# A change to a kernel

A Trainium2 kernel in Tile. Each change is traced through the code before it is run; then its result is given, and at the end why.

## The inputs

From the reference program:

~~~python
D_MODEL = 1024
BATCH = 1
SEQ = 512
DEPTH = 4
N_MIXERS = 3
N_A = (DEPTH + 2) // 3
N_B = (DEPTH + 1) // 3
N_C = DEPTH // 3
ROPE_THETA = 10000.0
RMS_EPS = 1e-6
NEG_INF = -1e30
ADA_INIT_STD = 0.02
MLA_HEADS = 8
MLA_NOPE = 128
MLA_ROPE = 64
MLA_V = 128
MLA_Q_LORA = 256
MLA_KV_LORA = 128
MLA_BLOCK_Q = 128
MLA_WIDTH = MLA_HEADS * MLA_V
MLA_IN = MLA_Q_LORA + MLA_KV_LORA + MLA_ROPE + MLA_WIDTH
SWA_HEADS = 16
SWA_KV_HEADS = 2
SWA_HEAD_DIM = 64
SWA_WINDOW = 128
SWA_BLOCK_Q = 128
SWA_WIDTH = SWA_HEADS * SWA_HEAD_DIM
SWA_KV_W = SWA_KV_HEADS * SWA_HEAD_DIM
SWA_IN = SWA_WIDTH + 2 * SWA_KV_W + SWA_WIDTH
NSA_HEADS = 16
NSA_KV_HEADS = 4
NSA_HEAD_DIM = 64
NSA_CMP_BLOCK = 32
NSA_CMP_STRIDE = 16
NSA_CMP_HIDDEN = 128
NSA_SEL_BLOCK = 64
NSA_N_SELECT = 16
NSA_WINDOW = 512
NSA_BLOCK_Q = 64
NSA_FORCE_BONUS = 1e4
NSA_WIDTH = NSA_HEADS * NSA_HEAD_DIM
NSA_KV_W = NSA_KV_HEADS * NSA_HEAD_DIM
NSA_IN = NSA_WIDTH + 6 * NSA_KV_W + 3 * NSA_HEADS + NSA_WIDTH
~~~

The reference program's inputs, by name, type and shape:

~~~text
x: float32 [1, 512, 1024]
c: float32 [1, 1024]
positions: int32 [1, 512]
norm_g: float32 [4, 1024]
ada_w: float32 [4, 1024, 3072]
ada_b: float32 [4, 3072]
mla_w_in: float32 [2, 1024, 1472]
mla_q_norm_g: float32 [2, 256]
mla_kv_norm_g: float32 [2, 128]
mla_w_q_b: float32 [2, 256, 1536]
mla_w_kv_b: float32 [2, 128, 2048]
mla_w_out: float32 [2, 1024, 1024]
swa_w_in: float32 [1, 1024, 2304]
swa_sinks: float32 [1, 16]
swa_w_out: float32 [1, 1024, 1024]
nsa_w_in: float32 [1, 1024, 3632]
nsa_cmp_pos: float32 [1, 32, 64]
nsa_w_cmp_k1: float32 [1, 2048, 128]
nsa_w_cmp_k2: float32 [1, 128, 64]
nsa_w_cmp_v1: float32 [1, 2048, 128]
nsa_w_cmp_v2: float32 [1, 128, 64]
nsa_w_out: float32 [1, 1024, 1024]
final_norm_g: float32 [1024]
~~~

## The kernel

This version passes the check below. Parts that the changes do not touch are left out, as marked.

~~~python
from collections import deque
from contextlib import ExitStack
import numpy as np
import concourse.bass as bass
import concourse.tile as tile
from concourse import mybir
F32 = mybir.dt.float32
F32R = mybir.dt.float32r
I32 = mybir.dt.int32
AF = mybir.ActivationFunctionType
OP = mybir.AluOpType
PSUM = bass.MemoryType.PSUM
DEPTH = 4
D = 1024
S = 512
P = 128
NT = S // P
KT = D // P
EPS = 1e-6
NEG = -1e30
MLA_IN = 1472
SWA_IN = 2304
NSA_IN = 3632
WB = 8
BANKS = ((2, 3, 2, 1), (2, 3, 2, 1), (2, 3, 2, 1))
RB = 5
PE_ADA = {0: 2}
ACT_K = (1, 3, 5, 6, 7)
INV_FREQ_BITS = [
# ... lines 30 to 33 left out
def _two_pi_parts():
    rest, parts = 6.283185307179586, []
    for bits in (7, 9, 9, 20):
        m, e = np.frexp(rest)
        q = np.ldexp(np.round(np.ldexp(m, bits)), int(e) - bits)
        parts.append(float(q))
        rest -= q
    return parts
def dr(ap, off, dims):
    return bass.AP(tensor=ap.tensor, offset=ap.offset + off, ap=[list(d) for d in dims])
class K:
    def __init__(self, ctx, tc, A, out, layers=DEPTH):
        self.ctx, self.tc, self.nc, self.A, self.out = ctx, tc, tc.nc, A, out
        self.layers = layers
        self.fill, self.mods = deque(), deque()
        self.run()
    def split_dve(self, hi, lo, src):
        self.nc.scalar.activation(hi, src, AF.Copy)
        self.nc.vector.tensor_sub(lo, src, hi.bitcast(F32))
    def mm3(self, out, ah, al, bh, bl, start, stop):
        mm = self.nc.tensor.matmul
        mm(out, ah, bh, start=start, stop=False, skip_group_check=True)
        mm(out, ah, bl, start=False, stop=False, skip_group_check=True)
        mm(out, al, bh, start=False, stop=stop, skip_group_check=True)
    def rsqrt(self, half, n, y):
        nc = self.nc
        nc.vector.tensor_scalar(y.bitcast(I32), half.bitcast(I32), -0.5, 1593268703.0 - 2.0 ** 31, op0=OP.mult, op1=OP.add)
        t = self.small.tile([P, n], F32, name="rs_t", tag=f"rs_t{n}")
        for _ in range(3):
            if n == 1:
                nc.vector.scalar_tensor_tensor(t, y, half, y, op0=OP.mult, op1=OP.mult)
                nc.vector.tensor_scalar(y, t, -1.5, y, op0=OP.add, op1=OP.mult)
            else:
                nc.vector.tensor_mul(t, y, y)
                nc.vector.tensor_mul(t, t, half)
                nc.vector.scalar_tensor_tensor(y, t, -1.5, y, op0=OP.add, op1=OP.mult)
    def wpiece(self, src, off, dims, shape, parts=None, into=None):
        nc = self.nc
        if into is None:
            wh = self.stream.tile([P] + shape, F32R, name="wh", tag="wh", bufs=WB)
            wl = self.stream.tile([P] + shape, F32R, name="wl", tag="wl", bufs=WB)
        else:
            wh, wl = into
        raw = self.stream.tile([P] + shape, F32, name="raw", tag="raw", bufs=RB)
        if parts is None:
            nc.sync.dma_start(raw, dr(src, off, dims))
        else:
            for view, o, d in parts(raw):
                nc.sync.dma_start(view, dr(src, o, d))
        nc.scalar.activation(wh, raw, AF.Copy)
        nc.gpsimd.tensor_sub(wl, raw, wh.bitcast(F32))
        return wh, wl
    def wchunk(self, src, ncol, c0, n, into=None):
        r = []
        nk = 512 // n
        for k0 in range(0, KT, nk):
            wh, wl = self.wpiece(src, k0 * P * ncol + c0, [[ncol, P], [P * ncol, nk], [1, n]], [nk, n],
                                 into=into and [t[:, k0:k0 + nk, :] for t in into])
            r += [(wh[:, k, :], wl[:, k, :]) for k in range(nk)]
        return r
    def pump(self, cost):
        self.credit += cost
        while self.fill and self.credit > 0:
            c, f = self.fill.popleft()
            f()
            self.credit -= c
    def pump_all(self):
        while self.fill:
            self.fill.popleft()[1]()
        self.credit = 0
    def mods_after(self, tile):
        self.condl = tile
        self.nc.vector.tensor_copy(tile[:, :KT], self.cond)
    def mod_steps(self, n):
        for _ in range(n):
            if self.mods:
                self.mods.popleft()()
    def proj_tm(self, i, w, n):
        ps = self.mmp.tile([P, 512], F32, name="mm")
        t = slice(i * P, (i + 1) * P)
        for k in range(KT):
            self.mm3(ps[:, :n], self.hTh[:, k, t], self.hTl[:, k, t], w[k][0], w[k][1], k == 0, k == KT - 1)
        return ps
    def transpose(self, out, in_):
        k = in_.shape[0]
        self.nc.tensor.transpose(out, in_, self.ident[:k, :k])
    def rope_parts(self, ps, H, i):
        nc = self.nc
        a = self.work.tile([P, H, 64], F32, name="rope_a", tag="rope_a", bufs=2)
        b = self.work.tile([P, H, 64], F32, name="rope_b", tag="rope_b", bufs=2)
        nc.vector.tensor_mul(a, ps, self.cos2[:, i, None, :].to_broadcast([P, H, 64]))
        for t in range(2):
            sn = self.sin2[:, i, None, t * 32:(t + 1) * 32].to_broadcast([P, H, 32])
            nc.vector.tensor_mul(b[:, :, t * 32:(t + 1) * 32], ps[:, :, (1 - t) * 32:(2 - t) * 32], sn)
        return a, b
    def rope(self, ps, H, i, out):
        a, b = self.rope_parts(ps, H, i)
        self.nc.gpsimd.tensor_add(out, a, b)
    def rope_twice(self, ps, H, i, out):
        a, b = self.rope_parts(ps, H, i)
        self.add_twice(out, a, b, H)
    def add_twice(self, out, a, b, H):
        self.nc.gpsimd.tensor_add(out, a[:, :, None, :].to_broadcast([P, H, 2, 64]),
                                  b[:, :, None, :].to_broadcast([P, H, 2, 64]))
    def consts(self, tmp):
        nc, A, cp = self.nc, self.A, self.const
        jp = tmp.tile([P, P], F32, name="jp")
        nc.gpsimd.iota(jp, pattern=[[1, P]], base=0, channel_multiplier=-1, allow_small_or_imprecise_dtypes=True)
        self.ident = cp.tile([P, P], F32, name="ident")
        nc.vector.tensor_scalar(self.ident, jp, 0.0, None, op0=OP.is_equal)
        self.ones = cp.tile([P, P], F32, name="ones")
        nc.vector.memset(self.ones, 1.0)
        self.mask = cp.tile([P, S], F32, name="mask")
        nc.vector.memset(self.mask, 0.0)
        nc.vector.tensor_scalar(self.mask[:, 384:], jp, 0.0, NEG, op0=OP.is_gt, op1=OP.mult)
        self.wmask = cp.tile([P, 256], F32, name="wmask")
        nc.vector.tensor_scalar(self.wmask[:, :128], jp, 0.0, NEG, op0=OP.is_le, op1=OP.mult)
        nc.vector.tensor_copy(self.wmask[:, 128:], self.mask[:, 384:])
        cq = tmp.tile([P, NT, 32], F32, name="cq")
        nc.gpsimd.iota(cq, pattern=[[P, NT], [-16, 32]], base=-31, channel_multiplier=1,
                       allow_small_or_imprecise_dtypes=True)
        self.cvalid = cp.tile([P, NT, 32], F32, name="cvalid")
        self.cmask = cp.tile([P, NT, 32], F32, name="cmask")
        nc.vector.tensor_scalar(self.cvalid, cq, 0.0, None, op0=OP.is_ge)
        nc.vector.tensor_scalar(self.cmask, cq, 0.0, NEG, op0=OP.is_lt, op1=OP.mult)
        cc = cp.tile([P, KT], F32, name="cc")
        nc.sync.dma_start(cc, dr(A["c"], 0, [[KT, P], [1, KT]]))
        th = cp.tile([P, KT], F32, name="c_th")
        self.cond = cp.tile([P, KT], F32, name="cond")
        nc.scalar.activation(th, cc, AF.Tanh, scale=0.5)
        nc.vector.scalar_tensor_tensor(self.cond, th, 1.0, cc, op0=OP.add, op1=OP.mult)
        nc.vector.tensor_scalar(self.cond, self.cond, 0.5, None, op0=OP.mult)
    def vectors(self, tmp):
        nc, A, cp = self.nc, self.A, self.const
        v1 = tmp.tile([P, P], F32, name="v1")
        nc.scalar.dma_start(v1[0:96, :], dr(A["ada_b"], 0, [[P, 96], [1, P]]))
        nc.scalar.dma_start(v1[96:128, :], dr(A["norm_g"], 0, [[P, 32], [1, P]]))
        v2 = tmp.tile([32, P], F32, name="v2")
# ... lines 172 to 175 left out
        ps = self.tpp.tile([P, 512], F32, name="tp")
        self.transpose(ps[:, :P], v1)
        self.transpose(ps[:, P:P + 32], v2)
        self.vec = cp.tile([P, 160], F32, name="vec")
        nc.vector.tensor_copy(self.vec, ps[:, :160])
    def angles(self):
        nc, A, cp = self.nc, self.A, self.const
        pi = cp.tile([P, NT], I32, name="pos_i")
        nc.sync.dma_start(pi, dr(A["positions"], 0, [[1, P], [P, NT]]))
        pf = cp.tile([P, NT], F32, name="pos_f")
        nc.vector.tensor_copy(pf, pi)
        fr = cp.tile([P, 32], F32, name="freq")
        nc.sync.dma_start(fr, dr(A["inv_freq"], 0, [[0, P], [1, 32]]))
        with self.tc.tile_pool(name="trig", bufs=1, reuse_waits="tile") as tp:
            r = tp.tile([P, NT, 32], F32, name="tr_r")
            q = tp.tile([P, NT, 32], F32, name="tr_q")
            qi = tp.tile([P, NT, 32], I32, name="tr_i")
# ... lines 193 to 201 left out
            a = tp.tile([P, NT, 32], F32, name="tr_a")
# ... lines 203 to 205 left out
            self.cos2 = cp.tile([P, NT, 64], F32, name="cos2")
            self.sin2 = cp.tile([P, NT, 64], F32, name="sin2")
# ... lines 208 to 212 left out
        self.negsink = cp.tile([P, 16], F32, name="negsink")
        nc.sync.dma_start(self.negsink, dr(A["swa_sinks"], 0, [[0, P], [1, 16]]))
        nc.vector.tensor_scalar(self.negsink, self.negsink, -1.0, None, op0=OP.mult)
    def ada_cols(self, l, third, k, ps):
        nc = self.nc
        col = l * 24 + third * 8 + k
        if (l, third) not in self.mod:
            self.mod[l, third] = self.adap.tile([P, KT], F32, name="ada_v", tag=f"ada_v{third}", bufs=3)
        n = ps.shape[1]
        v = self.mod[l, third][:, k:k + n]
        nc.vector.tensor_add(v, ps, self.vec[:, col:col + n])
        if third == 1:
            nc.vector.scalar_tensor_tensor(v, v, 1.0, self.vec[:, 96 + l * 8 + k:96 + l * 8 + k + n],
                                           op0=OP.add, op1=OP.mult)
    def queue_mods(self, *thirds):
        late = []
        for t in thirds:
            if t[0] < self.layers:
                loads, cols = self.ada_steps(*t)
                n = 4 if self.acc_bufs > 1 else 0
                self.mods += loads[:n] + late + loads[n:]
                late = [cols]
        self.mods += [lambda: None] * 2 + late
    def ada_steps(self, l, third, pool=False):
        nc, A = self.nc, self.A
        acc = []
        def load(k):
            def f():
                if third == 2 and k == 2:
                    self.g = self.adap.tile([P, D], F32, name="gbc", tag="gbc", bufs=1)
                    nc.sync.dma_start(self.g, dr(A["ada_b"], l * 3 * D + 2 * D, [[0, P], [1, D]]))
                if k == 0:
                    acc.append(self.adaw.tile([P, D], F32, name="ada_acc", tag="ada_acc", bufs=self.acc_bufs))
                for c in range(0, D, 512):
                    a = acc[0][:, c:c + 512]
                    w = self.adaw.tile([P, 512], F32, name="ada_w", tag="ada_w", bufs=3)
# ... lines 249 to 260 left out
        def rows():
            for c in range(0, D, 512):
                ps = self.sp.tile([P, 512], F32, name="s")
                nc.tensor.matmul(ps, self.ones, acc[0][:, c:c + 512], start=True, stop=True)
                nc.vector.tensor_add(self.g[:, c:c + 512], ps, self.g[:, c:c + 512])
        def cols():
            ps = self.sp.tile([P, 512], F32, name="s")
            for t in range(KT):
                nc.tensor.matmul(ps[:, t:t + 1], acc[0][:, t * P:(t + 1) * P], self.ones[:, 0:1],
                                 start=True, stop=True, skip_group_check=True)
            self.ada_cols(l, third, 0, ps[:, :KT])
        return [load(k) for k in range(KT)], rows if third == 2 else cols
    def mean_sq(self, x, n, pool):
        nc = self.nc
        junk = pool.tile([P, D], F32, name="sq_junk", tag="sq_junk", bufs=1)
        ss = self.small.tile([P, 1], F32, name="ss", tag="ss")
        nc.scalar.activation(junk[:, :n], x, AF.Square, accum_out=ss)
        nc.vector.tensor_scalar(ss, ss, 0.5 / n, 0.5 * EPS, op0=OP.mult, op1=OP.add)
        return ss
    def load_x(self, src, i, pool, eng=None):
        x = pool.tile([P, D], F32, name=f"x{i}")
        (eng or self.nc.scalar).dma_start(x, dr(src, i * P * D, [[D, P], [1, D]]))
        return x
    def part_sq(self, x, c, sq, pool):
        nc = self.nc
        junk = pool.tile([P, 256], F32, name="sq_junk", tag="sq_junk", bufs=1)
        nc.scalar.activation(junk, x[:, c * 256:(c + 1) * 256], AF.Square, accum_out=sq[:, c:c + 1])
        if c == 2:
            nc.vector.tensor_reduce(sq[:, 4:5], sq[:, 0:3], mybir.AxisListType.X, OP.add)
            nc.vector.tensor_scalar(sq[:, 4:5], sq[:, 4:5], 0.5 / D, 0.5 * EPS, op0=OP.mult, op1=OP.add)
        elif c == 3:
            nc.vector.tensor_scalar(sq[:, 5:6], sq[:, 3:4], 0.5 / D, sq[:, 4:5], op0=OP.mult, op1=OP.add)
    def norm_stats(self, x, sq, pool):
        rstd = self.small.tile([P, 1], F32, name="rstd", tag="rstd")
        self.rsqrt(sq[:, 5:6], 1, rstd)
        xn = pool.tile([P, D], F32, name="xn", tag="xn", bufs=2)
        self.nc.vector.tensor_scalar(xn, x, rstd, None, op0=OP.mult)
        return xn
    def norm_tile(self, l, i, x, sq, pool):
        nc = self.nc
        xn = self.norm_stats(x, sq, pool)
        hf = pool.tile([P, KT, P], F32, name="hf", tag="hf", bufs=2)
        t = slice(i * P, (i + 1) * P)
        for half in range(2):
            ps = self.tpp.tile([P, 512], F32, name="tp")
# ... lines 306 to 317 left out
    def new_sg(self):
        self.sg = self.sgp.tile([P, KT, S], F32, name="sg", tag="sg", bufs=1)
    def new_hT(self):
        self.side = "left" if self.side == "right" else "right"
        self.hpool = self.tc.alloc_tile_pool(name="hT", bufs=1, side=self.side, reuse_waits="tile")
        self.nhTh = self.hpool.tile([P, KT, S], F32R, name="hTh")
        self.nhTl = self.hpool.tile([P, KT, S], F32R, name="hTl")
    def gate_tile(self, src, ncol, c0, f, psum=None):
        nc = self.nc
        w = self.wchunk(src, ncol, c0 + f * P, P)
        ps = psum.tile([P, 512], F32, name="o") if psum else self.mmp.tile([P, 512], F32, name="mm")
        for k in range(KT):
            self.mm3(ps, w[k][0], w[k][1], self.hTh[:, k, :], self.hTl[:, k, :], k == 0, k == KT - 1)
        self.gate_done(ps, f)
    def gate_steps(self, src, ncol, c0, fs):
        for f in fs:
            w = self.wchunk(src, ncol, c0 + f * P, P)
            ps = self.mmp.tile([P, 512], F32, name="mm")
            for k in range(KT):
                for a, b in ((w[k][0], self.hTh), (w[k][0], self.hTl), (w[k][1], self.hTh)):
                    self.nc.tensor.matmul(ps, a, b[:, k, :], start=k == 0 and a is w[k][0] and b is self.hTh,
                                          stop=k == KT - 1 and a is w[k][1])
                    if k == KT - 1 and a is w[k][1]:
                        self.gate_done(ps, f)
                    yield
    def gate_done(self, ps, f):
        nc = self.nc
        th = self.work.tile([P, 512], F32, name="g_th", tag="g_th", bufs=1)
        nc.scalar.activation(th, ps, AF.Tanh, scale=0.5)
# ... lines 347 to 356 left out
    def gate_units(self, src, ncol, c0, fs, psum=None):
        return [(5.1, lambda f=f: self.gate_tile(src, ncol, c0, f, psum)) for f in fs]
    def out_proj(self, l, src):
# ... lines 360 to 364 left out
        ogp = self.tc.alloc_tile_pool(name="og", bufs=1, side=self.side, reuse_waits="tile")
        if not last:
            self.new_hT()
        with self.tc.tile_pool(name="norm", bufs=1, reuse_waits="tile") as np_, \
                self.tc.tile_pool(name="res", bufs=1, reuse_waits="tile") as op, \
                self.tc.tile_pool(name="adaw", bufs=1, reuse_waits="tile") as self.adaw:
# ... lines 371 to 373 left out
            for i in range(NT):
                t = slice(i * P, (i + 1) * P)
                oh = ogp.tile([P, KT, P], F32R, name=f"ogh{i}")
                ol = ogp.tile([P, KT, P], F32R, name=f"ogl{i}")
# ... lines 378 to 380 left out
            sq = [np_.tile([P, 6], F32, name=f"sq{i}") for i in range(NT)]
            w = [w1, self.wchunk(src, D, 256, 256)]
            sgw = self.sgp.tile([P, 2 * KT, 256], F32R, name="sgw", tag="sg", bufs=1)
            w.append(self.wchunk(src, D, 512, 256, into=(sgw[:, :KT], sgw[:, KT:])))
            w.append(self.wchunk(src, D, 768, 256, into=[op.tile([P, KT, 256], F32R, name=f"w3{h}") for h in "hl"]))
            ys = {}
            if last:
                gfin = np_.tile([P, D], F32, name="gfin")
                nc.scalar.dma_start(gfin, dr(self.A["final_norm_g"], 0, [[0, P], [1, D]]))
            def chunk(c, i):
                cs = slice(c * 256, (c + 1) * 256)
                ps = self.mmp.tile([P, 512], F32, name="mm") if c == 0 or (c + i) % 2 else self.op.tile([P, 512], F32, name="o")
# ... lines 393 to 395 left out
                t = op.tile([P, 256], F32, name="res", tag="res", bufs=3)
# ... lines 397 to 399 left out
                if last:
                    if c == 0:
                        ys[i] = np_.tile([P, D], F32, name=f"y{i}")
                    nc.gpsimd.tensor_mul(ys[i][:, cs], xs[i][:, cs], gfin[:, cs])
            for i in range(NT):
                chunk(0, i)
                if i == 0:
                    self.mods_after(op.tile([P, 256], F32, name="res", tag="res", bufs=3))
# ... lines 408 to 420 left out
    def final_tile(self, i, x, y, sq):
        nc, A = self.nc, self.A
        if self.layers < DEPTH:
            nc.sync.dma_start(dr(self.out, i * P * D, [[D, P], [1, D]]), x)
            return
        rstd = self.small.tile([P, 1], F32, name="rstd", tag="rstd")
        self.rsqrt(sq[:, 5:6], 1, rstd)
        n = 512
        nc.vector.tensor_scalar(y[:, :n], y[:, :n], rstd, None, op0=OP.mult)
        nc.sync.dma_start(dr(self.out, i * P * D, [[D, P], [1, n]]), y[:, :n])
        nc.scalar.activation(y[:, n:], y[:, n:], AF.Copy, scale=rstd)
        nc.scalar.dma_start(dr(self.out, i * P * D + n, [[D, P], [1, D - n]]), y[:, n:])
    def probs(self, s, L, mask, scale, init, p, gate=None, extra=None):
        nc = self.nc
        W = L + (1 if extra is not None else 0)
        nm = self.small.tile([P, 1], F32, name="negm", tag="negm")
        nc.vector.tensor_tensor_reduce(p[:, :L], s, mask, -scale, init, op0=OP.add, op1=OP.min, accum_out=nm)
        if extra is not None:
            nc.gpsimd.tensor_copy(p[:, L:W], extra)
        sm = self.small.tile([P, 1], F32, name="sume", tag="sume")
        nc.scalar.activation(p[:, :W], p[:, :W], AF.Exp, bias=nm, scale=-1.0, accum_out=sm)
        r = self.small.tile([P, 1], F32, name="rsum", tag="rsum")
        nc.vector.reciprocal(r, sm)
        nc.gpsimd.tensor_scalar(p[:, :L], p[:, :L], r, 0.5 if gate is None else gate, op0=OP.mult, op1=OP.mult)
    def heads_out(self, o, kt, i, ap):
# ... lines 446 to 448 left out
        oc = ap.tile([P, 2, P], F32, name="oc", tag="oc", bufs=2)
# ... lines 450 to 461 left out
    def q_heads(self, q, i, qs):
        nc = self.nc
        tp = self.tpp.tile([P, 512], F32, name="tp")
        for h in range(2):
            self.transpose(tp[:, h * P:(h + 1) * P], q[:, 2 * h:2 * h + 2].rearrange("p t d -> p (t d)"))
        t3 = tp[:, :256].rearrange("p (h q) -> p h q", h=2)
        d = qs.rearrange("p (a b) q -> p a b q", b=2)[:, :, :, i * P:(i + 1) * P]
        for b in range(2):
            hi, lo = slice(64 * b, 64 * b + 64), slice(64 - 64 * b, 128 - 64 * b)
            nc.scalar.activation(d[hi, :, b], t3[hi], AF.Copy)
            nc.vector.tensor_sub(d[lo, :, b], t3[hi], d[hi, :, b].bitcast(F32))
    def k_heads(self, kr, H, i, kh, kl):
        tp = self.tpp.tile([P, 512], F32, name="tp")
        for h in range(H):
            self.transpose(tp[:, h * P:(h + 1) * P], kr[:, h].rearrange("p t d -> p (t d)"))
        t3 = tp[:, :H * P].rearrange("p (h q) -> p h q", h=H)
        t = slice(i * P, (i + 1) * P)
        self.split_dve(kh[:, :, t], kl[:, :, t], t3)
    def p_transposed(self, blocks, ap):
        tp = self.tpp.tile([P, 512], F32, name="tp")
        for g, b in enumerate(blocks):
            self.transpose(tp[:, g * P:(g + 1) * P], b)
        ph = ap.tile([P, 512], F32R, name="pth", tag="pth", bufs=self.pt_bufs)
        pl = ap.tile([P, 512], F32R, name="ptl", tag="ptl", bufs=self.pt_bufs)
        self.split_dve(ph, pl, tp)
        return ph, pl
    def mla(self, l, j, first=None):
        nc, A, tc = self.nc, self.A, self.tc
        scale = 192.0 ** -0.5
        w_in = dr(A["mla_w_in"], j * D * MLA_IN, [[1, 1]])
# ... lines 492 to 494 left out
        ep = e_ctx.enter_context(tc.tile_pool(name="mla_e", bufs=1, reuse_waits="tile"))
        qnh = ep.tile([P, 2, S], F32R, name="qnh")
        qnl = ep.tile([P, 2, S], F32R, name="qnl")
        kvh = ep.tile([P, S], F32R, name="kvh")
        kvl = ep.tile([P, S], F32R, name="kvl")
        kph = ep.tile([P, 1, S], F32R, name="kph")
        kpl = ep.tile([P, 1, S], F32R, name="kpl")
        with tc.tile_pool(name="mla_a", bufs=1, side="right" if l else "left", reuse_waits="tile") as ap:
            ss = ap.tile([P, 8], F32, name="mss")
            lat = []
            w = None if first else self.wchunk(w_in, MLA_IN, 0, 448)
            for i in range(NT):
                ps = first[i] if first else self.proj_tm(i, w, 448)
                a = ap.tile([P, 448], F32, name=f"lat{i}")
# ... lines 509 to 513 left out
            for i in range(NT):
                a = lat[i]
                junk = ap.tile([P, 256], F32, name="ljunk", tag="ljunk", bufs=1)
# ... lines 517 to 520 left out
            rs = ap.tile([P, 8], F32, name="mrs")
# ... lines 522 to 525 left out
            for f in range(3):
                tp = self.tpp.tile([P, 512], F32, name="tp")
# ... lines 528 to 534 left out
            for i in range(NT):
                k1 = ap.tile([P, 1, 2, 64], F32, name="kpe", tag="kpe", bufs=2)
# ... lines 537 to 543 left out
        with tc.tile_pool(name="adaw", bufs=1, reuse_waits="tile") as self.adaw, \
                tc.tile_pool(name="mla_l", bufs=1, reuse_waits="tile") as ap:
            qpe, v, wg, heads = {}, {}, {}, {}
            def load_qpe(g4):
                qpe[g4] = self.wpiece(w_qb, g4 * 768 + 128, None, [2, 4, 64], parts=lambda raw: [
                    (raw[:, k], g4 * 768 + 128 + k * P * 1536, [[1536, P], [192, 4], [1, 64]]) for k in range(2)])
            def q_rot(g4, i):
                wq = qpe[g4]
                if i == 0:
                    qpe[g4, "qs"] = ap.tile([P, 4, S], F32R, name="qs", tag="qs", bufs=2)
                t = slice(i * P, (i + 1) * P)
                ps = self.mmp.tile([P, 512], F32, name="mm")
                for k in range(2):
                    self.mm3(ps[:, :256], qnh[:, k, t], qnl[:, k, t], wq[0][:, k].rearrange("p h d -> p (h d)"),
                             wq[1][:, k].rearrange("p h d -> p (h d)"), k == 0, k == 1)
                q1 = ap.tile([P, 4, 64], F32, name="qpe", tag="qpe", bufs=2)
                self.rope(ps[:, :256].rearrange("p (h d) -> p h d", d=64), 4, i, q1)
                self.q_heads(q1, i, qpe[g4, "qs"])
            def load_pair(g2):
                wg[g2] = (self.wpiece(w_kvb, g2 * 512, [[2048, P], [1, 512]], [2, 256]),
                          self.wpiece(w_qb, 0, None, [2, 2, 128], parts=lambda raw: [
                              (raw[:, k], g2 * 384 + k * P * 1536, [[1536, P], [192, 2], [1, 128]])
                              for k in range(2)]))
            def values(g2, i):
                if i == 0:
                    v[g2] = (ap.tile([P, NT, 256], F32R, name="vh", tag="vh", bufs=2),
                             ap.tile([P, NT, 256], F32R, name="vl", tag="vl", bufs=2))
                w = wg[g2][0]
                t = slice(i * P, (i + 1) * P)
                ps = self.mmp.tile([P, 512], F32, name="mm")
                self.mm3(ps[:, :256], kvh[:, t], kvl[:, t], w[0][:, :, 128:256], w[1][:, :, 128:256], True, True)
                self.split_dve(v[g2][0][:, i, :], v[g2][1][:, i, :], ps[:, :256])
            def head_qk(h):
                (kw, qw), hg = wg[h // 2], h % 2
                ps = self.mmp.tile([P, 512], F32, name="mm")
                for k in range(2):
                    self.mm3(ps, qw[0][:, k, hg], qw[1][:, k, hg], qnh[:, k, :], qnl[:, k, :], k == 0, k == 1)
                qh = ap.tile([P, S], F32R, name="qh", tag="qh", bufs=2)
                ql = ap.tile([P, S], F32R, name="ql", tag="ql", bufs=2)
                self.split_dve(qh, ql, ps)
                ps = self.mmp.tile([P, 512], F32, name="mm")
                self.mm3(ps, kw[0][:, hg, 0:128], kw[1][:, hg, 0:128], kvh, kvl, True, True)
                kh = ap.tile([P, S], F32R, name="khn", tag="khn", bufs=2)
                kl = ap.tile([P, S], F32R, name="kln", tag="kln", bufs=2)
# ... lines 588 to 616 left out
    def mla_head(self, ap, h, qk, kph, kpl, qs, vh, vl, scale):
# ... lines 618 to 620 left out
        o = self.op.tile([P, 512], F32, name="o")
        mm = nc.tensor.matmul
        for half in range(2):
            nb = 2 * half + 2
            pth = ap.tile([P, nb, 256], F32R, name="mpth", tag=f"mpth{half}", bufs=1)
            ptl = ap.tile([P, nb, 256], F32R, name="mptl", tag=f"mptl{half}", bufs=1)
            for ii in range(2):
                i = 2 * half + ii
                L = (i + 1) * P
                t = slice(i * P, (i + 1) * P)
                s = self.sp.tile([P, 512], F32, name="s")
# ... lines 632 to 636 left out
                p = ap.tile([P, S], F32, name="p", tag="p", bufs=4)
                self.probs(s[:, :L], L, self.mask[:, S - L:], scale, 3e38, p)
                tp = self.tpp.tile([P, 512], F32, name="tp")
# ... lines 640 to 659 left out
    def swa(self, l, j):
        nc, A, tc = self.nc, self.A, self.tc
        scale = 64.0 ** -0.5
        w_in = A["swa_w_in"]
        mm = nc.tensor.matmul
# ... lines 665 to 667 left out
        with tc.tile_pool(name="adaw", bufs=1, reuse_waits="tile") as self.adaw, \
                tc.tile_pool(name="swa_kq", bufs=1, side="right", reuse_waits="tile") as kp, \
                tc.tile_pool(name="swa", bufs=1, reuse_waits="tile") as ap:
            wk = self.wchunk(w_in, SWA_IN, 1024, 256)
            kh = kp.tile([P, 2, S], F32R, name="kh")
            kl = kp.tile([P, 2, S], F32R, name="kl")
            v2 = kp.tile([P, 2, NT, P], F32R, name="v2")
            wq, qs = {}, {}
            def keys(i):
                ps = self.proj_tm(i, wk, 256)
                kr = kp.tile([P, 2, 2, 64], F32, name="kr", tag="kr", bufs=2)
                self.rope_twice(ps[:, 0:128].rearrange("p (h d) -> p h d", d=64), 2, i, kr)
                self.k_heads(kr, 2, i, kh, kl)
                self.split_dve(v2[:, :, i, 0:64], v2[:, :, i, 64:128],
                               ps[:, 128:256].rearrange("p (g d) -> p g d", d=64))
            def queries(c, i):
                if i == 0:
                    wq[c] = self.wchunk(w_in, SWA_IN, c * 256, 256)
                    qs[c] = kp.tile([P, 4, S], F32R, name="qs", tag="qs", bufs=2)
                ps = self.proj_tm(i, wq[c], 256)
                q1 = kp.tile([P, 4, 64], F32, name="qr", tag="qr", bufs=2)
                self.rope(ps[:, :256].rearrange("p (h d) -> p h d", d=64), 4, i, q1)
                self.q_heads(q1, i, qs[c])
# ... lines 691 to 693 left out
            self.mods_after(kp.tile([P, 256], F32, name="kr", tag="kr", bufs=2))
# ... lines 695 to 697 left out
            def advance(n, ins):
                with tc.issue_after(ins.ins):
                    for _ in range(n):
                        next(late, None)
            for c in range(4):
# ... lines 703 to 707 left out
                for i in range(NT):
                    j0 = max(i - 1, 0)
                    L = (i + 1 - j0) * P
                    pp = []
                    for h in range(4):
                        s = self.sp.tile([P, 512], F32, name="s")
# ... lines 714 to 716 left out
                        p = ap.tile([P, 260], F32, name="pw", tag="pw", bufs=16)
# ... lines 718 to 722 left out
                    o = self.op.tile([P, 512], F32, name="o")
# ... lines 724 to 736 left out
    def nsa(self, l, j):
        nc, A, tc = self.nc, self.A, self.tc
        scale = 64.0 ** -0.5
        w_in = A["nsa_w_in"]
        mm = nc.tensor.matmul
        self.pt_bufs = 3
        stack = ExitStack()
        self.acc_bufs = 1
        self.adaw = stack.enter_context(tc.tile_pool(name="adaw", bufs=1, reuse_waits="tile"))
        self.queue_mods((l, 2), (l + 1, 0))
        qp = stack.enter_context(tc.tile_pool(name="nsa_q", bufs=1, reuse_waits="tile"))
        kc = qp.tile([P, 4, 64], F32R, name="kc")
        vcs = [qp.tile([P, 128], F32R, name=f"vc{g}") for g in range(4)]
        wk, wq, kv_, qs = {}, {}, {}, {}
        def keys(kv, i):
            if i == 0:
                wk[kv] = []
                for k0 in range(0, KT, 2):
                    wh, wl = self.wpiece(w_in, 0, None, [2, 256], parts=lambda raw: [
                        (raw[:, :, b * 64:(b + 1) * 64], k0 * P * NSA_IN + 1536 + b * 256 + kv * 64,
                         [[NSA_IN, P], [P * NSA_IN, 2], [1, 64]]) for b in range(4)])
                    wk[kv] += [(wh[:, k, :], wl[:, k, :]) for k in range(2)]
                kv_[kv] = (qp.tile([P, 2, S], F32R, name="khs", tag="khs", bufs=2),
                           qp.tile([P, 2, S], F32R, name="kls", tag="kls", bufs=2),
                           qp.tile([P, 2, NT, P], F32R, name="v2n", tag="v2n", bufs=2))
            kh, kl, v2 = kv_[kv]
            ps = self.proj_tm(i, wk[kv], 256)
            kr = qp.tile([P, 2, 2, 64], F32, name="krn", tag="krn", bufs=3)
            kp = ps[:, :256].rearrange("p (b t d) -> p b t d", b=2, d=64)
            self.rope_twice(kp[:, :, 0, :], 2, i, kr)
            self.k_heads(kr, 2, i, kh, kl)
            self.split_dve(v2[:, :, i, 0:64], v2[:, :, i, 64:128], kp[:, :, 1, :])
        def queries(kv, i):
            if i == 0:
                wq[kv] = self.wchunk(w_in, NSA_IN, kv * 256, 256)
                qs[kv] = qp.tile([P, 4, S], F32R, name="qs", tag="qs", bufs=2)
            ps = self.proj_tm(i, wq[kv], 256)
            q1 = qp.tile([P, 4, 64], F32, name="qr", tag="qr", bufs=2)
            self.rope(ps[:, :256].rearrange("p (h d) -> p h d", d=64), 4, i, q1)
            self.q_heads(q1, i, qs[kv])
        with tc.tile_pool(name="cmp", bufs=1, side="right", reuse_waits="tile") as ap:
            x2 = [self.cmp_start(ap) for _ in range(2)]
            wc = [self.wchunk(w_in, NSA_IN, 1024 + 256 * kv, 256) for kv in range(2)]
            for i in range(NT):
                for kv in range(2):
                    self.cmp_tokens(ap, i, wc[kv], x2[kv])
            w = self.wchunk(w_in, NSA_IN, 2560, P)
            ps = self.mmp.tile([P, 512], F32, name="mm")
            for k in range(KT):
                self.mm3(ps, w[k][0], w[k][1], self.hTh[:, k, :], self.hTl[:, k, :], k == 0, k == KT - 1)
            th = ap.tile([48, 512], F32, name="bgt")
            nc.scalar.activation(th, ps[:48], AF.Tanh, scale=0.5)
            tp = self.tpp.tile([P, 512], F32, name="tp")
            for i in range(NT):
                self.transpose(tp[:, i * 48:(i + 1) * 48], th[:, i * P:(i + 1) * P])
            gt = qp.tile([P, NT, 48], F32, name="bg")
            nc.vector.tensor_scalar(gt, tp[:, :192].rearrange("p (i c) -> p i c", i=NT), 0.25, 0.25,
                                    op0=OP.mult, op1=OP.add)
            for i in range(NT):
                keys(0, i)
            self.mods_after(qp.tile([P, 256], F32, name="krn", tag="krn", bufs=3))
            self.fill += [(2.6, lambda i=i: queries(0, i)) for i in range(NT)]
            self.fill += self.gate_units(w_in, NSA_IN, 2608, (0, 1))
            for kv in range(2):
                self.cmp_mlp(ap, kv, x2[kv], kc, vcs)
            self.pump_all()
        with tc.tile_pool(name="nsa", bufs=1, reuse_waits="tile") as ap:
            ptch = ap.tile([P, 512], F32R, name="ptch")
            ptcl = ap.tile([P, 512], F32R, name="ptcl")
# ... lines 806 to 808 left out
            def probs_of(kv):
                pcs[kv] = self.cmp_probs(ap, kc, qs[kv], kv, gt, scale)
            late = self.gate_steps(w_in, NSA_IN, 2608, (6, 7))
            def advance(n, ins):
                with tc.issue_after(ins.ins):
                    for _ in range(n):
                        next(late, None)
            probs_of(0)
            for kv in range(4):
                kh, kl, v2 = kv_[kv]
                if kv < 3:
                    self.fill += [(2.6, lambda i=i: queries(kv + 1, i)) for i in range(NT)]
                    self.fill += [(2.6, lambda i=i: keys(kv + 1, i)) for i in range(NT)]
                    self.fill.append((1.8, lambda: probs_of(kv + 1)))
                self.fill += self.gate_units(w_in, NSA_IN, 2608, [(2, 3), (4, 5), (), ()][kv])
                total = sum(a for a, _ in self.fill)
                for i in range(NT):
                    L = (i + 1) * P
                    t = slice(i * P, (i + 1) * P)
                    o = self.op.tile([P, 512], F32, name="o")
                    tp = self.tpp.tile([P, 512], F32, name="tp")
                    for h in range(4):
                        self.transpose(tp[:32, h * P:(h + 1) * P], pcs[kv][:, i, h, :])
                    self.split_dve(ptch[:32], ptcl[:32], tp[:32])
                    mm(o, vcs[kv], ptch, start=True, stop=False)
                    mm(o, vcs[kv], ptcl, start=False, stop=False)
                    for b in range(2):
                        pp = []
                        for h in range(4):
                            s = self.sp.tile([P, 512], F32, name="s")
                            mm(s[:, :L], qs[kv][:, h, t], kh[:, b, :L], start=True, stop=False)
                            last = mm(s[:, :L], qs[kv][:, h, t], kl[:, b, :L], start=False, stop=True)
                            p = ap.tile([P, S], F32, name="p", tag="p", bufs=8)
                            gc = (kv * 4 + h) * 3 + 1 + b
                            self.probs(s[:, :L], L, self.mask[:, S - L:], scale, 3e38, p, gate=gt[:, i, gc:gc + 1])
                            pp.append(p)
                        self.pump(total * (i + 1) / 20)
                        for jb in range(i + 1):
# ... lines 847 to 858 left out
    def cmp_start(self, ap):
        nc = self.nc
        pos = self.vec[:, 128:144]
        xh = ap.tile([P, 8, 4, 38], F32R, name="xh", tag="xh", bufs=2)
        xl = ap.tile([P, 8, 4, 38], F32R, name="xl", tag="xl", bufs=2)
        posh = ap.tile([P, 16], F32R, name="posh", tag="posh", bufs=2)
        posl = ap.tile([P, 16], F32, name="posl", tag="posl", bufs=2)
        self.split_dve(posh, posl, pos)
        for e in (1, 34, 36):
            nc.vector.memset(xh[:, :, :, e].bitcast(F32), 0.0)
            nc.vector.memset(xl[:, :, :, e].bitcast(F32), 0.0)
        for e, lp in ((0, 0), (35, 8)):
            nc.vector.tensor_copy(xh[:, :, :, e], pos[:, lp:lp + 8, None].to_broadcast([P, 8, 4]))
            nc.vector.tensor_copy(xl[:, :, :, e], posl[:, lp:lp + 8, None].to_broadcast([P, 8, 4]))
        return xh, xl
    def cmp_tokens(self, ap, i, w, x2):
        nc = self.nc
        ps = self.proj_tm(i, w, 256)
        xt = ap.tile([P, 4, 2, 64], F32, name="xt", tag="xt", bufs=2)
        nc.scalar.activation(xt, ps[:, :256].rearrange("p (g d) -> p g d", d=64)[:, :, None, :]
                             .to_broadcast([P, 4, 2, 64]), AF.Copy)
        tp = self.tpp.tile([P, 512], F32, name="tp")
        for g in range(4):
            self.transpose(tp[:, g * P:(g + 1) * P], xt[:, g].rearrange("p t d -> p (t d)"))
        t5 = tp.rearrange("p (g n l r) -> p l g n r", g=4, n=8, l=8)
        for r in range(2):
            rows = slice(64 * r, 64 * r + 64)
            hi, lo = (x[rows, :, :, 2 + 8 * i:10 + 8 * i] for x in x2)
            self.split_dve(hi, lo, t5[rows, :, :, :, r])
    def cmp_mlp(self, ap, kv, x2, kc, vcs):
        nc, A = self.nc, self.A
        name = "kv"[kv]
        xh, xl = x2
        ps = self.mmp.tile([P, 512], F32, name="mm")
        pv = ps[:, :144].rearrange("p (g n) -> p g n", n=36)
        for lp in range(16):
            if lp % 4 == 0:
                self.pump(2.6)
                self.mod_steps(1)
                w1 = self.wpiece(A[f"nsa_w_cmp_{name}1"], lp * P * P, [[P, P], [P * P, 4], [1, P]], [4, P])
            a, b = (0, 0) if lp < 8 else (3, 2)
            mh, ml = xh[:, lp % 8, :, a:a + 34], xl[:, lp % 8, :, a:a + 34]
            self.mm3(pv[:, :, b:b + 34], w1[0][:, lp % 4], w1[1][:, lp % 4], mh, ml, lp == 0, lp == 15)
        w2h, w2l = self.wpiece(A[f"nsa_w_cmp_{name}2"], 0, [[64, P], [0, 2], [1, 64]], [2, 64])
        bias = ap.tile([P, 1], F32, name="cbias", tag="cbias", bufs=2)
        nc.vector.tensor_copy(bias, pv[:, 0, 0:1])
        nc.vector.tensor_add(bias, pv[:, 0, 34:35], bias)
        hid = ap.tile([P, 4, 32], F32, name="hid", tag="hid", bufs=2)
        nc.vector.memset(hid, 0.0)
        nc.vector.tensor_scalar(hid[:, :, 0:31], pv[:, :, 2:33], bias, None, op0=OP.add)
        th = ap.tile([P, 4, 32], F32, name="hth", tag="hth", bufs=2)
        nc.scalar.activation(th, hid, AF.Tanh, scale=0.5)
        nc.vector.scalar_tensor_tensor(hid, th, 1.0, hid, op0=OP.add, op1=OP.mult)
        hh = ap.tile([P, 4, 32], F32R, name="hh", tag="hh", bufs=2)
        hl = ap.tile([P, 4, 32], F32R, name="hl", tag="hl", bufs=2)
        nc.scalar.activation(hh, hid, AF.Copy, scale=0.5)
        nc.vector.scalar_tensor_tensor(hl, hid, 0.5, hh.bitcast(F32), op0=OP.mult, op1=OP.subtract)
        ps = self.mmp.tile([P, 512], F32, name="mm")
        hh, hl = hh.rearrange("p g n -> p (g n)"), hl.rearrange("p g n -> p (g n)")
        if kv == 0:
            self.mm3(ps[:, :128], w2h.rearrange("p a d -> p (a d)"), w2l.rearrange("p a d -> p (a d)"), hh, hl,
                     True, True)
            p4 = ps[:, :128].rearrange("p (g n) -> p g n", n=32)
            self.split_dve(kc[:, :, 0:32], kc[:, :, 32:64], p4)
        else:
            self.mm3(ps[:, :64], hh, hl, w2h[:, 0, :], w2l[:, 0, :], True, True)
            for g in range(4):
                vc = vcs[g]
                nc.vector.memset(vc.bitcast(F32), 0.0)
                vt = ap.tile([32, 64], F32, name="vt", tag="vt", bufs=2)
                nc.scalar.activation(vt, ps[g * 32:(g + 1) * 32, :64], AF.Copy)
                self.split_dve(vc[0:32, 0:64], vc[0:32, 64:128], vt)
    def cmp_probs(self, ap, cm, qs, kv, gt, scale):
        nc = self.nc
        mm = nc.tensor.matmul
        pc = ap.tile([P, 4, 4, 32], F32, name="pc", tag="pc", bufs=2)
        for a in range(2):
            s = self.sp.tile([P, 512], F32, name="s")
# ... lines 937 to 950 left out
        m = self.small.tile([P, 16], F32, name="cm_m", tag="cm_m")
# ... lines 952 to 957 left out
        sm = self.small.tile([P, 16], F32, name="cm_s", tag="cm_s")
# ... lines 959 to 966 left out
    def run(self):
        tc, ctx = self.tc, self.ctx
        self.mod = {}
        self.acc_bufs = 2
        pool = lambda name, bufs=1, **k: ctx.enter_context(tc.tile_pool(name=name, bufs=bufs, **k))
        self.const = pool("const")
        self.xd = pool("xd", space=bass.MemoryType.DRAM).tile([S, D], F32, name="xd")
        self.small = pool("small", 8)
        self.work = pool("work")
        self.adap = pool("ada")
        self.stream = pool("stream")
        self.sgp = pool("sg")
        self.psum = None
        self.banks(2, 2, 2, 2)
        self.new_sg()
        self.credit = 0
        self.gated, self.stored = set(), []
        first = self.start()
        self.condl = self.cond
        self.queue_mods((0, 2, True), (1, 0, True))
        for l in range(self.layers):
            self.hTh, self.hTl = self.nhTh, self.nhTl
            if l == 0:
                self.gated = {0}
            else:
                self.gated = set()
            self.stored = []
            kind, j = l % 3, l // 3
            if l:
                self.new_sg()
                self.banks(*BANKS[kind])
            if kind == 0:
                self.mla(l, j, first if l == 0 else None)
            elif kind == 1:
                self.swa(l, j)
            else:
                self.nsa(l, j)
        self.psum.close()
    def banks(self, *n):
        if self.psum:
            self.psum.close()
        self.psum = ExitStack()
        self.mmp, self.tpp, self.sp, self.op = (
            self.psum.enter_context(self.tc.tile_pool(name=name, bufs=k, space=PSUM, reuse_waits="tile"))
            for name, k in zip(("mmp", "tpp", "sp", "op"), n))
    def start(self):
        nc, A, tc = self.nc, self.A, self.tc
        self.side = "left"
        self.new_hT()
        self.hTh, self.hTl = self.nhTh, self.nhTl
        with tc.tile_pool(name="first", bufs=1, reuse_waits="tile") as ap:
# ... lines 1018 to 1020 left out
            for x in xs:
                ss = self.mean_sq(x, D, ap)
                rstd = self.small.tile([P, 1], F32, name="rstd", tag="rstd")
                self.rsqrt(ss, 1, rstd)
                nc.vector.tensor_scalar(x, x, rstd, None, op0=OP.mult)
            ps = [p.tile([P, 512], F32, name=n) for p, n in ((self.sp, "s"), (self.op, "o")) for _ in range(2)]
            gate = self.mmp.tile([P, 512], F32, name="mm")
            wts = {}
            def prep(k):
                aw = ap.tile([P, KT, 2, P], F32, name="aw", tag="aw", bufs=5)
# ... lines 1031 to 1036 left out
                mp = self.mmp.tile([P, 512], F32, name="mm")
                on_pe = PE_ADA.get(k, 0)
                if on_pe < 2:
                    acc = ap.tile([P, 2, P], F32, name="facc", tag="facc", bufs=4)[:, on_pe:]
                    nc.vector.tensor_scalar(acc, aw[:, 0, on_pe:], self.cond[:, 0:1], None, op0=OP.mult)
                    for r in range(1, KT):
                        nc.vector.scalar_tensor_tensor(acc, aw[:, r, on_pe:], self.cond[:, r:r + 1], acc,
                                                       op0=OP.mult, op1=OP.add)
                for t in range(2):
                    if t < on_pe:
                        for r in range(KT):
                            nc.tensor.matmul(mp[:, t:t + 1], aw[:, r, t], self.cond[:, r:r + 1], start=r == 0,
                                             stop=r == KT - 1, skip_group_check=True)
                    else:
                        nc.tensor.matmul(mp[:, t:t + 1], acc[:, t - on_pe], self.ones[:, 0:1], start=True, stop=True,
                                         skip_group_check=True)
                for t in range(2):
                    self.ada_cols(0, t, k, mp[:, t:t + 1])
                tp = self.tpp.tile([P, 512], F32, name="tp")
                for i in range(NT):
                    self.transpose(tp[:, i * P:(i + 1) * P], xs[i][:, k * P:(k + 1) * P])
                hf = ap.tile([P, S], F32, name="fhf", tag="fhf", bufs=2)
                nc.scalar.activation(hf, tp, AF.Identity, scale=self.mod[0, 1][:, k:k + 1],
                                     bias=self.mod[0, 0][:, k:k + 1])
                nc.scalar.activation(self.nhTh[:, k, :], hf, AF.Copy)
                nc.gpsimd.tensor_sub(self.nhTl[:, k, :], hf, self.nhTh[:, k, :].bitcast(F32))
            prep(0)
            for k in range(KT):
# ... lines 1065 to 1069 left out
                for i in range(NT):
                    t = slice(i * P, (i + 1) * P)
                    self.mm3(ps[i][:, :448], self.nhTh[:, k, t], self.nhTl[:, k, t], wh, wl, k == 0, k == KT - 1)
                self.mm3(gate, gh[:, k % 4], gl[:, k % 4], self.nhTh[:, k, :], self.nhTl[:, k, :], k == 0, k == KT - 1)
            self.gate_done(gate, 0)
        return ps
NAMES = ["x", "c", "positions", "norm_g", "ada_w", "ada_b", "mla_w_in", "mla_q_norm_g", "mla_kv_norm_g",
         "mla_w_q_b", "mla_w_kv_b", "mla_w_out", "swa_w_in", "swa_sinks", "swa_w_out", "nsa_w_in", "nsa_cmp_pos",
         "nsa_w_cmp_k1", "nsa_w_cmp_k2", "nsa_w_cmp_v1", "nsa_w_cmp_v2", "nsa_w_out", "final_norm_g"]
def build(nc, tc, A, out, layers=DEPTH):
    with ExitStack() as ctx:
        K(ctx, tc, A, out, layers)
def kernel(**inputs):
    import concourse.bacc as bacc
    from concourse.bass_utils import run_bass_kernel_spmd
    nc = bacc.Bacc("TRN2", target_bir_lowering=False, num_devices=1)
    arrays, A = {}, {}
    for name in NAMES:
        a = np.ascontiguousarray(inputs[name])
        arrays[name] = a
        A[name] = nc.dram_tensor(name, a.shape, mybir.dt.from_np(a.dtype), kind="ExternalInput").ap()
    inv = np.array(INV_FREQ_BITS, np.uint32).view(np.float32).reshape(1, 32)
    arrays["inv_freq"] = inv
    A["inv_freq"] = nc.dram_tensor("inv_freq", inv.shape, F32, kind="ExternalInput").ap()
    out = nc.dram_tensor("out", (1, S, D), F32, kind="ExternalOutput").ap()
    with tile.TileContext(nc, schedule_with_timeline_sim=True) as tc:
# ... lines 1096 to 1098 left out
~~~

## The check

Each version is built for the chip and then run in the instruction-level simulator with its race detector on. The run must end, and the outputs must be finite and agree with the reference within bounds. A version can fail by a data race, a semaphore race, a deadlock, NaN or inf, wrong values, a read of memory that it has not written, or a refusal by the build. The simulator fills memory that was never written with NaN and refuses most reads of bytes that still belong to an earlier tile. Tile gives a tile its slot at its first write; tiles of one tag take their slots in the order in which the code first writes them, while other ready work may be reordered; a deadlock over slots is found when the kernel is built.

## Change 1, to the kernel above

~~~diff
--- before.py
+++ after.py
@@ -42,9 +42,10 @@
 def dr(ap, off, dims):
     return bass.AP(tensor=ap.tensor, offset=ap.offset + off, ap=[list(d) for d in dims])
 class K:
-    def __init__(self, ctx, tc, A, out, layers=DEPTH):
+    def __init__(self, ctx, tc, A, out, layers=DEPTH, dump=None):
         self.ctx, self.tc, self.nc, self.A, self.out = ctx, tc, tc.nc, A, out
         self.layers = layers
+        self.dump = dump
         self.fill, self.mods = deque(), deque()
         self.run()
     def split_dve(self, hi, lo, src):
@@ -776,22 +777,20 @@
             self.q_heads(q1, i, qs[kv])
         with tc.tile_pool(name="cmp", bufs=1, side="right", reuse_waits="tile") as ap:
             x2 = [self.cmp_start(ap) for _ in range(2)]
-            wc = [self.wchunk(w_in, NSA_IN, 1024 + 256 * kv, 256) for kv in range(2)]
+            wc = [self.wchunk(w_in, NSA_IN, 1024, 256), []]
+            for k in range(KT):
+                wc[1].append(self.wpiece(w_in, 0, None, [304], parts=lambda raw: [
+                    (raw[:, c:c + n], k * P * NSA_IN + o, [[NSA_IN, P], [1, n]])
+                    for c, n, o in ((0, 256, 1280), (256, 48, 2560))]))
+            bgt = ap.tile([P, NT, 48], F32, name="bgt")
             for i in range(NT):
                 for kv in range(2):
-                    self.cmp_tokens(ap, i, wc[kv], x2[kv])
-            w = self.wchunk(w_in, NSA_IN, 2560, P)
-            ps = self.mmp.tile([P, 512], F32, name="mm")
-            for k in range(KT):
-                self.mm3(ps, w[k][0], w[k][1], self.hTh[:, k, :], self.hTl[:, k, :], k == 0, k == KT - 1)
-            th = ap.tile([48, 512], F32, name="bgt")
-            nc.scalar.activation(th, ps[:48], AF.Tanh, scale=0.5)
-            tp = self.tpp.tile([P, 512], F32, name="tp")
-            for i in range(NT):
-                self.transpose(tp[:, i * 48:(i + 1) * 48], th[:, i * P:(i + 1) * P])
+                    ps = self.proj_tm(i, wc[kv], 304 if kv else 256)
+                    self.cmp_tokens(ap, i, ps, x2[kv])
+                    if kv:
+                        nc.scalar.activation(bgt[:, i], ps[:, 256:304], AF.Tanh, scale=0.5)
             gt = qp.tile([P, NT, 48], F32, name="bg")
-            nc.vector.tensor_scalar(gt, tp[:, :192].rearrange("p (i c) -> p i c", i=NT), 0.25, 0.25,
-                                    op0=OP.mult, op1=OP.add)
+            nc.vector.tensor_scalar(gt, bgt, 0.25, 0.25, op0=OP.mult, op1=OP.add)
             for i in range(NT):
                 keys(0, i)
             self.mods_after(qp.tile([P, 256], F32, name="krn", tag="krn", bufs=3))
@@ -871,9 +870,8 @@
             nc.vector.tensor_copy(xh[:, :, :, e], pos[:, lp:lp + 8, None].to_broadcast([P, 8, 4]))
             nc.vector.tensor_copy(xl[:, :, :, e], posl[:, lp:lp + 8, None].to_broadcast([P, 8, 4]))
         return xh, xl
-    def cmp_tokens(self, ap, i, w, x2):
-        nc = self.nc
-        ps = self.proj_tm(i, w, 256)
+    def cmp_tokens(self, ap, i, ps, x2):
+        nc = self.nc
         xt = ap.tile([P, 4, 2, 64], F32, name="xt", tag="xt", bufs=2)
         nc.scalar.activation(xt, ps[:, :256].rearrange("p (g d) -> p g d", d=64)[:, :, None, :]
                              .to_broadcast([P, 4, 2, 64]), AF.Copy)
@@ -1092,7 +1090,8 @@
     arrays["inv_freq"] = inv
     A["inv_freq"] = nc.dram_tensor("inv_freq", inv.shape, F32, kind="ExternalInput").ap()
     out = nc.dram_tensor("out", (1, S, D), F32, kind="ExternalOutput").ap()
-    with tile.TileContext(nc, schedule_with_timeline_sim=True) as tc:
+    with tile.TileContext(nc) as tc:
         build(nc, tc, A, out)
     r = run_bass_kernel_spmd(nc, [arrays], core_ids=[0])
     return r.results[0]["out"]
+TLS=True
~~~

### Trace

**Step 1. Hunks in order.**
- `K.__init__` gains `dump=None` and stores `self.dump`. No buffer is touched.
- In `nsa`, `wc` becomes one 4-piece `wchunk` plus a list of eight `wpiece` calls of shape `[304]`. This touches tags `wh`, `wl` (`bufs=WB`) and `raw` (`bufs=RB`) in `stream`.
- A new tile `bgt` `[P, NT, 48]` is placed in the pool `cmp`. The old `[48, 512]` tile, its gate projection, its four transposes and its `tp` and `mm` tiles are removed.
- The token loop calls `proj_tm` itself, 304 columns wide for `kv` 1, and writes `bgt[:, i]` by a Tanh from `ps[:, 256:304]`.
- `gt` is computed from `bgt`.
- `cmp_tokens` takes `ps` instead of `w`.
- `kernel` drops `schedule_with_timeline_sim=True`, and a module-level `TLS=True` is added.

**Step 2. `dump` and `TLS`.** `build` calls `K(ctx, tc, A, out, layers)`, so `dump` defaults to None, and no printed line reads it. `TLS` is not read in a printed line either. Both are inert there.

**Step 3. Are the 304-column pieces addressed correctly?** For piece `k`, `parts` returns two views of `raw`. The first is `raw[:, 0:256]` from offset `k*P*NSA_IN + 1280`; the second is `raw[:, 256:304]` from `k*P*NSA_IN + 2560`. Both use dims `[[NSA_IN, P], [1, n]]`.

The old second chunk started at 1024 + 256 = 1280 and was 256 wide, so the first part matches. The branch gates started at column 2560 and only 48 rows of the result were used, so the second part matches too. Columns 2560 to 2607 precede the 2608 used by `gate_units`.

Could the lambda see a late `k`? `wpiece` calls `parts(raw)` before it returns, within the same trip, and the names `c`, `n`, `o` belong to the comprehension. The addresses hold. All 304 columns of `raw` are written before the copy into `wh`.

**Step 4. Operand shapes in `proj_tm`.** `wc[1][k]` is the pair `(wh, wl)`, each `[P, 304]`. `ps[:, :304]` takes 304 × 4 = 1216 bytes, inside one 2 KiB bank, so the Trainium skill's rule of at most 512 fp32 columns per matmul output is kept. With `wc[0]`, `wchunk` returns eight `[P, 256]` slices from four pieces, as before. The matmul shapes agree.

**Step 5. The gate arithmetic.** Token tile `i` puts tokens on partitions, so `ps[:, 256:304]` is already token-major. Previously the values were produced column-major and transposed. `bgt[:, i]` is written for `i` = 0, 1, 2, 3, all four before `gt` reads `bgt`. The result 0.25·tanh + 0.25 has the same layout `[P, NT, 48]`. ScalarE may read PSUM and write SBUF. `bgt` takes 768 bytes per partition against 2048 for the old tile, so space shrinks there. No wrong value arises from this hunk.

**Step 6. How many `wh` slots do the live weights need?** In `wchunk`, `n` = 256 gives `nk = 512 // n` = 2, so `k0` runs 0, 2, 4, 6, which is four pieces. The passing code has two such chunks: 4 + 4 = 8 `wh` tiles and 8 `wl` tiles, exactly `WB = 8`.

The changed code has 4 + 8 = 12 of each. The tag is the same, because `into` is None: `self.stream.tile([P] + shape, F32R, name="wh", tag="wh", bufs=WB)`. A smaller tile still takes a whole slot, since the slots of a tag are sized to its largest tile. The number of slots remains eight.

The question is whether the first four tiles can be released before the last four of `wc[1]` are needed.

**Step 7. First trips by hand.** Number the `wh` tiles 1 to 12 in code order. Tiles 1 to 4 are `wc[0]`, with two `k` values each. Tiles 5 to 12 are `wc[1][0]` to `wc[1][7]`. First writes follow this order, through `nc.scalar.activation(wh, raw, AF.Copy)`. Once older users of the tag are gone, tiles 1 to 8 fill the eight slots. Tile 9, which is `wc[1][4]`, needs one of tiles 1 to 8 released.

- Trip `i=0, kv=0`: `proj_tm(0, wc[0], 256)` reads tiles 1 to 4. They are read again at `i` = 1, 2, 3, so none is released.
- Trip `i=0, kv=1`: `proj_tm(0, wc[1], 304)` reads tile 5 at `k=0` up to tile 8 at `k=3`. At `k=4` it needs tile 9, which has no slot.
- Tiles 5 to 8 are also read at `i` = 1, 2, 3, so they remain held.

Tile 1's last reader is `proj_tm(3, wc[0], 256)`, the seventh of the eight projections. Tile 5's is the eighth.

**Step 8. Can reordering rescue it?** Ready work may be reordered, so the scheduler could try to run the `wc[0]` projections for `i` = 1, 2, 3 ahead of the blocked one. Two tag orders test this.

PSUM tag `mm` in `mmp`: `BANKS[2]` is `(2, 3, 2, 1)`, so two slots. The code order of `mm` tiles is (0,0), (0,1), (1,0), (1,1), (2,0), (2,1), (3,0), (3,1), as (`i`, `kv`). Tile (0,0) finishes and is evacuated. Tile (0,1) is first written by its `k=0` matmul, then stalls at `k=4` and holds a slot. Tile (1,0) can take the other slot.

Tag `xt` in `cmp_tokens`: `bufs=2`, with the same code order. `xt` for (1,0) must be first written after `xt` for (0,1). The latter is a copy of the finished `ps` of (0,1), which waits for tile 9. So (1,0) is not evacuated, and both `mm` slots stay occupied.

Tile (2,0) therefore gets no bank. Even without the `xt` order, (1,1) would follow (1,0) into the free slot and stall at the same `k=4`, again filling both banks before (2,0). Projection (3,0) is unreachable either way.

**Step 9. The closed cycle.** `wh` tile 9 waits for the release of tile 1 or a later one. Tile 1 waits for projection (3,0). Projection (3,0) waits for an `mm` slot behind (0,1). Projection (0,1) waits for tile 9. No printed line breaks this. The `wl` tag has the same 12 against 8. The `raw` tag with five slots is transient, each tile being released after its copy and subtract, so it adds nothing.

**Step 10. The scheduler flag.** Dropping `schedule_with_timeline_sim=True` may alter the instruction order. The cycle in step 9 rests on slot counts and tag order, not on timing estimates, so the flag does not decide it. The lines after the `TileContext` are left out in the first listing, but the diff shows `build` and the run.

**Step 11. Weighing.** Addresses, shapes and gate values close cleanly. The one fault found is the demand for twelve simultaneous `wh`/`wl` tiles on eight slots. It holds on every schedule and is met while slots are assigned, before any value is computed. The forecast is a deadlock over slots, found when the kernel is built.

Verdict before the run: it deadlocks (chance of passing: 4 in 100).

### Result

The version deadlocked.

~~~text
DeadlockException: Deadlock detected!
Tile wh_6864 (needed by I-6869, InstActivation from kernel.py::84) is waiting for a slot of tag 'wh' (without tag= or offset=, a tile's tag is its name) of pool 'stream' (bufs=8); all of that tag's slots are held by wh_6812, wh_6818, wh_6824, wh_6830, wh_6836, wh_6843, wh_6850, wh_6857.
Tile raw_7198 (needed by I-7199, InstDMACopy from kernel.py::83) is waiting for a slot of tag 'raw' (without tag= or offset=, a tile's tag is its name) of pool 'stream' (bufs=5); all of that tag's slots are held by raw_6866, raw_6873, raw_6880, raw_6887, raw_7189.
Tile ada_w_7516 (needed by I-7517, InstDMACopy from kernel.py::250) is waiting for a slot of tag 'ada_w' (without tag= or offset=, a tile's tag is its name) of pool 'adaw' (bufs=3); all of that tag's slots are held by ada_w_7450, ada_w_7453, ada_w_7513.
Tile gbc_13548 (needed by I-13549, InstDMACopy from kernel.py::244) is waiting for a slot of tag 'gbc' (without tag= or offset=, a tile's tag is its name) of pool 'ada' (bufs=1); all of that tag's slots are held by gbc_7576.
Tile mm_7002 (needed by I-7003, InstMatmult from kernel.py::56) is waiting for a slot of tag 'mm' (without tag= or offset=, a tile's tag is its name) of pool 'mmp' (bufs=2); all of that tag's slots are held by mm_6929, mm_6966.
If the tiles on a line above must be live at the same time, raise bufs= for their tag or give some of them another tag.
  line 1093, in kernel: with tile.TileContext(nc) as tc:
~~~

## Trying a fix

Steps 6 to 9 found this fault. `wh_6864` is their tile 9, `wc[1][4]`; the eight holders are tiles 1 to 8, and `mm_6929` and `mm_6966` fill the two banks. A repair must let tiles 1 to 4 go before tile 9 is needed; running every `kv` 0 projection first does so without more space.

~~~diff
--- before.py
+++ after.py
@@ -784,6 +784,6 @@
                     for c, n, o in ((0, 256, 1280), (256, 48, 2560))]))
             bgt = ap.tile([P, NT, 48], F32, name="bgt")
-            for i in range(NT):
-                for kv in range(2):
+            for kv in range(2):
+                for i in range(NT):
                     ps = self.proj_tm(i, wc[kv], 304 if kv else 256)
                     self.cmp_tokens(ap, i, ps, x2[kv])
~~~

The four projections for `kv` 0 read only tiles 1 to 4 and nothing ahead of them in the `mm` or `xt` order needs tile 9. Their end frees four slots for tiles 9 to 12, so `wc[1]` holds exactly eight. The `raw` tiles of 9 to 12 wait in four of five slots, which those projections do not need. No tile is added. Both `xh`/`xl` pairs already have two slots. The risk left is a fault that the deadlock hid. Chance of passing: 90 in 100.

The patched version passed the check.

The run confirms the cure: the patched version builds and its outputs agree with the reference, though it was not run on a chip. The 304-column projection and the token-major gate are kept. What is given up is the interleaving of `kv` 0 and `kv` 1 per token tile: `kv` 1 now comes after all four `kv` 0 projections. The try says that a repair "must let tiles 1 to 4 go before tile 9 is needed". That is too strict: a `WB` of 12 would also hold all twelve pieces in this loop, if SBUF has room. That was not tried. `dump` and `TLS` were not tested alone.

## Why change 1 failed

The deciding rule is the one the message states: a tile waits until a slot of its tag is free. A slot is freed only after its tile's last access, here a read, and a narrower piece still takes a whole slot. With the token loop outside, every piece of both weight lists stays live from the first token tile to the last. Before the change the same loop order was safe, because two 256-wide chunks make 4 + 4 = 8 pieces for eight slots.

On a chip. The build stops while the instructions are being ordered, so no program exists and nothing reaches a chip.

The trace in hindsight. The forecast was right, by the right cause. Steps 6 to 9 decided it.

Step 9 is false in part: "The `raw` tag with five slots is transient, each tile being released after its copy and subtract". The copy into the ninth piece cannot run, so raw_6866, raw_6873, raw_6880 and raw_6887 stay held. With raw_7189 all five slots are full and raw_7198 waits. This is a consequence, so the cycle stands.

The result bears out step 8 on reordering: both `mm` slots are held. The `wl` count of 12 against 8 is right, though the message does not list that tag. The patched version passed, so the deadlock hid no second fault that the check finds.

To carry over. When a weight chunk is split into more pieces of a shared tag, count all pieces that the loops use against `bufs`. If they exceed it, check that for each piece without a slot some earlier piece can have its last read without waiting for that piece.
